# A change to a kernel

A Trainium2 kernel in raw Bass. Each change is traced through the code before it is run; then its result is given, and at the end why.

## The inputs

From the reference program:

~~~python
D_MODEL = 1024
BATCH = 1
SEQ = 512
DEPTH = 4
CHUNK = 64
N_MIXERS = 3
CONV_A_WIDTH = 31
CONV_C_WIDTH = 3
SGU_BLOCK = 128
SGU_HEADS = 8
SGU_WIDTH = 2 * D_MODEL
SGU_GROUP = SGU_WIDTH // SGU_HEADS
D_FF = -(-8 * D_MODEL // (3 * 256)) * 256
D_PLE = 256
ALPHA = (2 * DEPTH) ** 0.25
BETA = (8 * DEPTH) ** -0.25
LN_EPS = 1e-5
N_A = (DEPTH + 2) // 3
N_B = (DEPTH + 1) // 3
N_C = DEPTH // 3
kernel_name = "interleaved_conv_sgu_shortconv_deepnorm_trunk"
_drawn_inputs = setup_inputs
def setup_inputs(seed: int = 0) -> dict:
    key = jax.random.key(seed)
    ks = jax.random.split(key, 32)
    f32 = jnp.float32
    def nrm(k, shape, scale):
        return jax.random.normal(k, shape, f32) * scale
    D, E = D_MODEL, SGU_WIDTH
    return {
        "x": nrm(ks[0], (BATCH, SEQ, D), 1.0),
        "p": nrm(ks[1], (DEPTH, BATCH, SEQ, D_PLE), 1.0),
        "a_w_pw1": nrm(ks[2], (N_A, D, 2 * D), D ** -0.5),
        "a_b_pw1": nrm(ks[3], (N_A, 2 * D), 0.02),
        "a_w_dw": nrm(ks[4], (N_A, CONV_A_WIDTH, D), CONV_A_WIDTH ** -0.5),
        "a_b_dw": nrm(ks[5], (N_A, D), 0.02),
        "a_ln_g": 1.0 + nrm(ks[6], (N_A, D), 0.02),
        "a_ln_b": nrm(ks[7], (N_A, D), 0.02),
        "a_w_pw2": nrm(ks[8], (N_A, D, D), BETA * D ** -0.5),
        "b_w_in": nrm(ks[9], (N_B, D, 2 * E), D ** -0.5),
        "b_b_in": nrm(ks[10], (N_B, 2 * E), 0.02),
        "b_ln_g": 1.0 + nrm(ks[11], (N_B, E), 0.02),
        "b_ln_b": nrm(ks[12], (N_B, E), 0.02),
        "b_w_s": nrm(ks[13], (N_B, SGU_HEADS, SGU_BLOCK, SGU_BLOCK), SGU_BLOCK ** -0.5),
        "b_b_s": 1.0 + nrm(ks[14], (N_B, SGU_HEADS, SGU_BLOCK), 0.02),
        "b_w_out": nrm(ks[15], (N_B, E, D), BETA * E ** -0.5),
        "c_w_in": nrm(ks[16], (N_C, D, 3 * D), D ** -0.5),
        "c_w_conv": nrm(ks[17], (N_C, CONV_C_WIDTH, D), CONV_C_WIDTH ** -0.5),
        "c_w_out": nrm(ks[18], (N_C, D, D), BETA * D ** -0.5),
        "ln1_g": 1.0 + nrm(ks[19], (DEPTH, D), 0.02),
        "ln1_b": nrm(ks[20], (DEPTH, D), 0.02),
        "ln2_g": 1.0 + nrm(ks[21], (DEPTH, D), 0.02),
        "ln2_b": nrm(ks[22], (DEPTH, D), 0.02),
        "ffn_w_gate": nrm(ks[23], (DEPTH, D, D_FF), D ** -0.5),
        "ffn_w_up": nrm(ks[24], (DEPTH, D, D_FF), D ** -0.5),
        "ffn_w_down": nrm(ks[25], (DEPTH, D_FF, D), BETA * D_FF ** -0.5),
        "ple_w_gate": nrm(ks[26], (DEPTH, D, D), D ** -0.5),
        "ple_w_proj": nrm(ks[27], (DEPTH, D_PLE, D), D_PLE ** -0.5),
        "ple_norm_g": 1.0 + nrm(ks[28], (DEPTH, D), 0.02),
    }
def setup_inputs(seed=0):
    import zlib
    import numpy as np
    out = dict(_drawn_inputs(seed))
    spreads = {}
    factors = {'a_b_pw1': 8.0,
     'a_b_dw': 8.0,
     'a_ln_g': 54.896,
     'a_ln_b': 55.532,
     'b_b_in': 8.0,
     'b_ln_g': 64.0,
     'b_ln_b': 64.0,
     'b_b_s': 64.0,
     'ple_norm_g': 3.228,
     'ln1_g': 3.374,
     'ln1_b': 3.429,
     'ln2_g': 3.327,
     'ln2_b': 3.459}
    for name, (base, spread) in spreads.items():
        noise = np.random.default_rng([zlib.crc32(name.encode()), seed]).standard_normal(out[name].shape)
        drawn = base * np.exp(spread * noise) if base else spread * noise
        out[name] = __import__('jax').numpy.asarray(drawn.astype(out[name].dtype))
    for name, factor in factors.items():
        out[name] = (out[name] * factor).astype(out[name].dtype)
    return out
~~~

## The kernel

This version passes the check below. Parts that the changes do not touch are left out, as marked.

~~~python
from contextlib import ExitStack
import concourse.bass as bass
from concourse import mybir
ALU = mybir.AluOpType
ACT = mybir.ActivationFunctionType
F32 = mybir.dt.float32
F32R = mybir.dt.float32r
P = 128
BANK = 512
D_MODEL = 1024
SEQ = 512
DEPTH = 4
# ... lines 13 to 24 left out
SEGMENT = P
VECTOR_TAPS = 12
SEGMENTS = ((0, None), (1, None), (2, None), (3, None), (4, None), (5, 0), (5, 1))
WHOLE = 5
# ... lines 29 to 31 left out
LAST = len(SEGMENTS) - 1
Z_READY = 3 + len(SEGMENTS) - 2
SQ_READY = len(SEGMENTS) - 1
# ... lines 35 to 54 left out
PAIRS = D_FF // P - 2 * PLAIN
PAIR_UNITS = 2
SPLIT_AT = 2 * PLAIN
WORK = 3
class Group:
    def __init__(self, stage, index, g, unit, units, mark):
        self.stage, self.index, self.g, self.unit, self.units, self.mark = stage, index, g, unit, units, mark
        self.tail_g, self.whole = g, None
    def used(self, ku):
        return self.mark + ku + 1 if ku < self.units - 1 else self.end()
    def tile(self, j):
        return self.mark + self.units - 1 + j + 1
    def end(self):
        return self.mark + self.units - 1 + TILES
class Stage:
    def __init__(self, kind, layer, k_tiles):
        self.kind, self.layer, self.k_tiles = kind, layer, k_tiles
        self.groups = []
        self.src0 = self.gate0 = self.prod0 = self.norm = self.apply = self.out0 = None
def plan():
    stages, freed = [], {}
    at = {"unit": 0, "g": 0, "mark": 0, "x": DT, "gate": 0, "prod": 0, "halves": 0, "apply": 0, "whole": 0, "pair": 0}
    def stage(kind, layer, k_tiles, n_groups, source=DT, skip=None, first=0):
        s = Stage(kind, layer, k_tiles)
        s.src0 = at["x"] - source
        s.halves = at["halves"]
        s.gate0, s.prod0 = at["gate"], at["prod"]
        gated = kind in ("conv_in", "short_in", "ffn_in")
        for i in range(first, first + n_groups):
            at["g"] += i == skip
            grp = Group(s, i, at["g"], at["unit"], PAIR_UNITS if kind == "ffn_pairs" else k_tiles // UK, at["mark"])
            s.groups.append(grp)
            at["g"] += 1
            at["unit"] += grp.units
            at["mark"] = grp.end()
            if gated or kind == "ple_gate":
                at["gate"] += 1 if gated else 2
            if gated or kind == "short_gate":
                at["prod"] += 1
            if kind == "ffn_pairs":
                at["pair"] += 1
            freed[grp.g] = {
                "conv_in": ("prod_ready", at["prod"]), "short_in": ("prod_ready", at["prod"]),
                "ffn_in": ("prod_ready", at["prod"]), "ffn_pairs": ("pair_out", at["pair"]), "short_gate": ("prod_ready", at["prod"]),
                "ple_gate": ("gate_ready", at["gate"]), "ple_proj": ("proj_freed", 2 * layer + i + 1),
                "sgu_u": ("gelu_u", i + 1), "sgu_v": ("vsum_ready", i + 1),
                "mixer_out": (("y_ready", 2 * at["halves"] + 2), ("z_pair", 4 * at["halves"] + 4))[i % 2],
                "ffn_out": (("y_ready", 2 * at["halves"] + 2), ("z_pair", 4 * at["halves"] + 4))[i % 2],
            }[kind]
            if kind in ("mixer_out", "ffn_out") and i == 1 and grp.units > SKEW:
                grp.whole = at["whole"]
                grp.tail_g = at["g"]
                freed[grp.tail_g] = freed[grp.g]
                freed[grp.g] = "z_whole", 2 * grp.whole + 2
                at["whole"] += 1
                at["g"] += 1
        stages.append(s)
        return s
    def norm_halves(s):
        s.norm = at["halves"]
        at["halves"] += 1
        apply(s)
    def apply(s):
        s.apply = at["apply"]
        at["apply"] += 1
    def write(s, tiles=DT):
        s.out0 = at["x"]
        at["x"] += tiles
    for layer in range(DEPTH):
        width = DT
        if layer % 3 == 0:
            s = stage("conv_in", layer, DT, 4)
            s.taps_g = at["g"]
            for i in (LAST - 1, LAST):
                freed[s.taps_g + i % 2] = ("moved_low", len(SEGMENTS) * (layer // 3) + i + 1)
            at["g"] += 2
            apply(s)
        elif layer % 3 == 1:
            table_g = at["g"]
            freed[table_g] = ("rowsum_saved", 1)
            at["g"] += 1
            stage("sgu_v", layer, DT, 4).table_g = table_g
            s = stage("sgu_u", layer, DT, 4, skip=2)
            later = at["g"]
            s.mix_g = [s.groups[1].g + 1, later, later + 2, later + 4]
            for q, g in enumerate(s.mix_g):
                freed[g] = ("uf_ready", TILES * (q + 1))
            freed[later + 3] = ("gelu_u", 4)
            at["g"] += 5
            width = ET
            write(s, ET)
        else:
            stage("short_in", layer, DT, 4)
            write(stage("short_gate", layer, DT, 2))
        norm_halves(stage("mixer_out", layer, width, 2, source=width))
        stage("ffn_in", layer, DT, PLAIN)
        stage("ffn_pairs", layer, DT, PAIRS)
        stage("ffn_out", layer, FT, 1)
        stage("ple_proj", layer, D_PLE // P, 2)
        norm_halves(stage("ffn_out", layer, FT, 1, first=1))
        write(stage("ple_gate", layer, DT, 2))
    return stages, at, freed
ROW_LIST = [("ln1_g", DEPTH), ("ln1_b", DEPTH), ("ln2_g", DEPTH), ("ln2_b", DEPTH), ("ple_norm_g", DEPTH),
        ("a_b_pw1", 4), ("a_b_dw", 2), ("a_ln_g", 2), ("a_ln_b", 2),
        ("b_b_in", 4), ("b_ln_g", 2), ("b_ln_b", 2), ("a_w_dw", 2 * TAPS_A), ("c_w_conv", TAPS_C)]
ROW0 = {}
N_ROWS = 0
for _name, _n in ROW_LIST:
    ROW0[_name] = N_ROWS
    N_ROWS += _n * DT
ROW_TILES = -(-N_ROWS // P)
N_ROW_DMAS = sum((ROW0[_name] + _n * DT - 1) // P - ROW0[_name] // P + 1 for _name, _n in ROW_LIST)
def trunk(nc, ins, out):
    stages, totals, freed = plan()
    by_kind = {}
    for s in stages:
        by_kind[s.kind, s.layer] = s
    ctx = ExitStack()
    with ctx:
        base = [nc.sbuf_base]
        def sb(name, words, dt=F32):
            at = -(-base[0] // 32) * 32
            base[0] = at + 4 * words
            return nc.alloc_sbuf_tensor_at(name, [P, words], dt, offset=at), at
        def also(name, words, dt, at):
            return nc.alloc_sbuf_tensor_at(name, [P, words], dt, offset=at)
        raw, raw_at = sb("raw", RING * UK * BANK)
        w_lo = also("w_lo", RING * UK * BANK, F32R, raw_at)
        w_hi, hi_at = sb("w_hi", RING * UK * BANK, F32R)
        w_hi_f32 = also("w_hi_f32", RING * UK * BANK, F32, hi_at)
        xf, _ = sb("xf", DT * SEQ)
        sb("a_pad", A_SHIFT)
        a_hi, a_at = sb("a_hi", DT * SEQ, F32R)
        a_lo, _ = sb("a_lo", DT * SEQ, F32R)
        rep, _ = sb("rep", ROWS)
        sb("h_pad", ROWS - A_SHIFT)
        a_f32 = also("a_f32", 2 * DT * SEQ, F32, a_at)
        h_hi, h_at = sb("h_hi", FT * SEQ, F32R)
        h_lo, _ = sb("h_lo", FT * SEQ, F32R)
        h_f32 = also("h_f32", 2 * FT * SEQ, F32, h_at)
        tmp, tmp_at = sb("tmp", 6 * SEQ)
        sums_lo = also("sums_lo", 2 * SEQ, F32R, tmp_at + 4 * 4 * SEQ)
        mean, mean_at = sb("mean", SEQ)
        var, _ = sb("var", SEQ)
        mean_var = also("mean_var", 2 * SEQ, F32R, mean_at)
        pair_sums = also("pair_sums", 2 * SEQ, F32, mean_at)
        rstd, rstd_at = sb("rstd", SEQ)
        ysum = also("ysum", SEQ, F32R, rstd_at)
        prm, _ = sb("prm", ROW_TILES * P)
# ... lines 204 to 208 left out
        psum = ctx.enter_context(nc.psum_tensor("psum", [P, 8 * BANK], F32))
# ... lines 210 to 215 left out
        def tile3(t, m, n, width=SEQ):
            return tiles(t, m, n, width).rearrange("p (n s) -> p n s", n=n)
        def many(ap, n):
            return ap.rearrange("p (o w) -> p o w", o=1).broadcast_to([P, n, ap.shape[1]])
        def bank(g, j, n=1):
            b = (g % 2) * TILES + j
            return psum[:, b * BANK:(b + n) * BANK]
        def banks3(g, j, n):
            return bank(g, j, n).rearrange("p (n s) -> p n s", n=n)
        def hcol(ap, h):
            return ap[:, h * HALF:(h + 1) * HALF]
        def tile3h(t, m, n, h):
            return tile3(t, m, n)[:, :, h * HALF:(h + 1) * HALF]
        def pair_bank(g, q, h):
            return bank(g, 2 * h + q).rearrange("p (n s) -> p n s", n=2)
        def pair_banks(g, q):
            return bank(g, 0, TILES).rearrange("p (h q n s) -> p h q n s", h=2, q=2, n=2)[:, :, q]
        def by_tiles(grp):
            return grp.stage.kind in ("ffn_in", "ple_gate") and grp.index == 1
        def half_bank(s, h, i):
            if s.kind == "conv_in":
                return bank(s.taps_g + (LAST + 1 + h) % 2, 2 + i)
            return bank(s.groups[-1].tail_g + 1, 2 * h + i)
        def centre_bank(s, h):
            return bank(s.groups[-1].g + 1, 2 * h if s.kind == "mixer_out" and s.layer % 3 == 0 else h)
        def by_halves(t, m):
            return tiles(t, m, 2).rearrange("p (n h s) -> p h n s", n=2, h=2)
        def gate_lo(m):
            return (h_hi, DT + m) if m < 6 else (h_lo, DT + m - 6)
        def norm_lo(s, m):
            return gate_lo(m) if s.kind == "ffn_out" else (a_lo, m)
        def normed_tile(s, m):
            return (h_f32, CONV_Y + m) if s.kind == "conv_in" else (xf, m)
        def normed_pair(s, q, h):
            t, m = normed_tile(s, 2 * q)
            return tile3h(t, m, 2, h)
        def col(name, vec, m=0):
            c = ROW0[name] + vec * DT + m
            return prm[:, c:c + 1]
        HL = FT
        CONV_AT = 8 * SEQ
        CW = PAD + SEQ + 2
        conv_x = h_f32[:, CONV_AT:CONV_AT + DT * CW].rearrange("p (m s) -> p m s", m=DT)
        CONV_Y = HL + 8
        PROJ, PROJ_SQ = DT, 0
        V_BIAS, ROW_SUM, B_S, W_T, W_S = HL + 10, HL + 14, HL + 16, HL + 18, HL + 20
        def u_tile(f):
            return (8 + f, h_hi, 8 + f) if f < FT - 8 else (HL + 8 + f - (FT - 8), h_lo, 8 + f - (FT - 8))
        p_raw = tile3(a_f32, 2, 2).rearrange("p n s -> p (n s)")
        pt_hi, pt_lo = tiles(a_hi, 4, 2), tiles(a_hi, 6, 2)
        x_in = a_f32[:, 0:TT * D_MODEL]
        v = a_f32[:, 0:TT * SGU_WIDTH].rearrange("p (t e) -> p t e", t=TT)
        SPLIT_LOW = CONV_AT + DT * CW
        BLOCK_WORDS = BLOCKS * ROWS
        rep_pair = prm[:, ROW_TILES * P - PAIR_ROWS:ROW_TILES * P]
        assert N_ROWS + PAIR_ROWS <= ROW_TILES * P
        assert CW % PHASES == 0 and A_BLOCKS * BLOCK_WORDS <= 2 * DT * SEQ
        assert SPLIT_LOW + (TAPS_A + 2) * PAIR_ROWS <= HL * SEQ
        def by_phase(ap, n=PHASES):
            return ap.rearrange("p (v q) -> p q v", q=n)
        SPLIT_HIGH = (CONV_Y + DT) * SEQ
        assert SPLIT_HIGH + (len(QUADS) - 1) * CW <= 2 * FT * SEQ and A_BLOCKS * BLOCK_WORDS + CW <= 2 * DT * SEQ
        def n_phases(n):
            return PHASES if n < A_BLOCKS else 2
        def conv_phases(n):
            t, at = (a_f32, A_BLOCKS * BLOCK_WORDS) if n == 0 else (h_f32, SPLIT_HIGH + (n - 1) * CW)
            return t[:, at:at + CW].rearrange("p (q v) -> p q v", q=n_phases(n))
        def tap_blocks(n):
            if n < A_BLOCKS:
                return a_f32[:, n * BLOCK_WORDS:(n + 1) * BLOCK_WORDS]
            return h_f32[:, SPLIT_LOW:SPLIT_LOW + (TAPS_A + 2) * PAIR_ROWS]
        def rows(ap, r):
            return ap[r * ROWS:(r + 1) * ROWS]
        def segment_bank(s, i, r):
            return bank(s.taps_g + i % 2, r)[:, 0:SEGMENT]
        def moves(s, i, high):
            n, h = SEGMENTS[i]
            n_q, size, at = n_phases(n), P // n_phases(n), SEGMENT * (h or 0)
            y = by_phase(tiles(h_f32, CONV_Y + QUADS[n]), n_q)
            return [(y[r * size:(r + 1) * size, n_q - 1 - j, at:at + SEGMENT],
                     segment_bank(s, i, r)[j * size:(j + 1) * size])
                    for r in range(n_q // 2 * high, n_q // 2 * (high + 1)) for j in range(n_q)]
        def moved(s, i):
            return len(SEGMENTS) * (s.layer // 3) + i + 1
        def mean_bank(s):
            return bank(s.taps_g, 0, 2).rearrange("p (h s) -> p h s", h=2)[:, :, SEQ // PHASES:SEQ // PHASES + HALF]
        def square(m):
            return tiles(h_f32, m - TILES)
        def prm_taps(s):
            c = ROW0["a_w_dw"] + s.layer // 3 * TAPS_A * DT
            return prm[:, c:c + TAPS_A * DT]
        SUM_HI, SUM_LO = SPLIT_AT + 2, SPLIT_AT + 2 + 2 * TILES
        assert SUM_LO + 2 * TILES <= FT
        def token_sum(c):
            hi, lo = (tiles(h_hi, at + 2 * c, 2) for at in (SUM_HI, SUM_LO))
            return hi, lo
        def sum_f32(c):
            return tiles(h_f32, SUM_LO + 2 * c, 2).rearrange("p (n s) -> p n s", n=TILES)
        def piece(ap, i, n=1):
            return ap[:, i * HALF:(i + n) * HALF]
        def blocks2(ap):
            return ap.rearrange("p (n s) -> p n s", n=2)
        def pair_slots(u):
            s, n = pair_unit(u)
            first = s.groups[0].unit
            if n % WORK == 0:
                return mean_var[:, 0:3 * HALF], tiles(h_hi, SPLIT_AT, 2), sums_lo[:, :], tiles(tmp, 4, 2)
            slots = [(first + WORK * (n % WORK - 1) + i) % RING for i in range(WORK)]
            return hi_u[slots[0]][:, 0:3 * HALF], hi_u[slots[1]], hi_u[slots[2]], hi_f32[slots[2]]
        def pair_work(p):
            return tiles(tmp, 2 * (p % 2), 2)
        def every_other(ap, j):
            return ap.rearrange("p (i j s) -> p j i s", i=2, j=2)[:, j]
        MIX_FIRST = TILES
        MIX_SPLITS = (2 * TILES - 1, 3 * TILES - 1)
        def uf_hi(f):
            if f < MIX_FIRST:
                return tiles(h_lo, ROW_SUM - HL + f)
            return tiles(h_hi, f - MIX_FIRST) if f < MIX_FIRST + DT else tiles(h_lo, f - MIX_FIRST - DT)
        def following(s):
            return stages[stages.index(s) + 1]
        def lo_of_unit(u):
            return lo_ready, u + 1
        OUT_PARTS = ((0, 4), (4, 2), (6, 2))
        def out_sb(m0, n):
            half, c = m0 // TILES, m0 % TILES * P
            return tile3(a_f32, TT * half, TT)[:, :, c:c + n * P]
        def out_bank(m):
            return stages[-1].groups[0 if m < TILES + 2 else 1].g, m % TILES if m < TILES else m % 2
        def out_psum(m0, n, t0=0, n_t=TT):
            g, c = out_bank(m0)
            return bank(g, t0, n_t).rearrange("p (t d) -> p t d", t=n_t)[:, :, c * P:(c + n) * P]
        used, stage_of = [], []
        for s in stages:
            for grp in s.groups:
                used += [grp.used(ku) for ku in range(grp.units)]
                stage_of += [s] * grp.units
        def is_pair(u):
            return u < len(stage_of) and stage_of[u].kind == "ffn_pairs"
        def pair_unit(u):
            s = stage_of[u]
            return s, u - s.groups[0].unit
        def pair_count(u):
            s, n = pair_unit(u)
            return PAIR_UNITS * PAIRS * s.layer + n + 1
        def work_freed(u):
            s, n = pair_unit(u)
            if n >= WORK:
                return pe_done, used[u - WORK]
# ... lines 365 to 426 left out
        taps_done = sem("taps_done")
        moved_high = sem("moved_high")
        moved_low = sem("moved_low")
# ... lines 430 to 469 left out
        by_name = {"prod_ready": prod_ready, "gate_ready": gate_ready, "proj_freed": proj_freed, "gelu_u": gelu_u,
                   "vsum_ready": vsum_ready, "y_ready": y_ready, "z_pair": z_pair, "z_whole": z_whole, "z_ready": z_ready,
                   "moved_low": moved_low, "rowsum_saved": rowsum_saved, "uf_ready": uf_ready, "pair_out": pair_out}
# ... lines 473 to 608 left out
        def _(pe):
# ... lines 610 to 626 left out
            def take_half(g):
                if g >= 2:
                    name, count = freed[g - 2]
# ... lines 630 to 696 left out
            def centre(s):
                pe.wait_ge(moved_low, moved(s, CENTRE_IN - 1))
# ... lines 699 to 702 left out
            def conv_stats(s, h):
                pe.wait_ge(moved_high, moved(s, LAST - 1 + h))
# ... lines 705 to 710 left out
            def quad_tap(s, i, e):
                n = SEGMENTS[i][0]
                for r in range(PHASES):
                    moving = rows(conv_phases(n), r)[:, e % PHASES, e // PHASES:e // PHASES + SEGMENT]
# ... lines 715 to 717 left out
            def pair_tap(s, i, e):
                n, at = SEGMENTS[i][0], e // 2 + SEGMENT * SEGMENTS[i][1]
                for r in range(2):
                    own = slice(r * PAIR_ROWS, (r + 1) * PAIR_ROWS)
                    last = pe.matmul(segment_bank(s, i, r), tap_blocks(n)[own, e * PAIR_ROWS:e * PAIR_ROWS + P],
                                     conv_phases(n)[own, e % 2, at:at + SEGMENT], start=(e == 0), stop=(e == PAIR_STEPS - 1))
                return last
            def conv_taps(s):
                c = s.layer // 3
                pe.wait_ge(pe_done, s.groups[-1].end())
                for i, (n, h) in enumerate(SEGMENTS):
                    if i < 2:
                        take_half(s.taps_g + i)
                    else:
                        pe.wait_ge(moved_high, moved(s, i - 2))
                        pe.wait_ge(moved_low, moved(s, i - 2))
# ... lines 734 to 737 left out
                    for e in range(VECTOR_TAPS if n == 0 else 0, STEPS if h is None else PAIR_STEPS):
# ... lines 739 to 741 left out
                        if i == LAST and e == STATS_AT:
# ... lines 743 to 926 left out
            def embed(s):
                name, count = freed[s.groups[0].g - 1]
# ... lines 929 to 1006 left out
        def _(act):
# ... lines 1008 to 1060 left out
            def move(s, i, high):
                act.wait_ge(taps_done, moved(s, i))
                for y, out_of in moves(s, i, high):
                    last = act.copy(y, out_of)
                last.then_inc(moved_high if high else moved_low, 1)
# ... lines 1066 to 1076 left out
            def conv_half_square(s, i):
                m, h = QUADS[SEGMENTS[i][0]], SEGMENTS[i][1]
                act.wait_ge(z_ready, Z_READY * (s.layer // 3) + i + 2)
                act.activation(hcol(square(m), h), hcol(tiles(h_f32, CONV_Y + m), h), ACT.Square).then_inc(sq_ready, 1)
            def embed(s, k):
                act.wait_ge(pt_done, 2 * s.layer + k + 1)
                act.copy(tiles(pt_hi, k), bank(s.groups[0].g + 1, k)).then_inc(pt_hi_ready, 1)
            def half_centre(s, h):
                act.wait_ge(y_centred, 2 * s.norm + h + 1)
                act.activation(hcol(mean, h), hcol(centre_bank(s, h), 0), ACT.Copy, scale=2.0)\
                    .then_inc(centre_kept, 1)
            def half_first_squares(s, h):
                act.wait_ge(z_centred, 2 * s.norm + h + 1)
                act.activation(tile3h(tmp, 0, 4, h), tile3h(xf, 0, 4, h), ACT.Square).then_inc(sq_first, 1)
            def half_squares(s, h):
                act.wait_ge(first_summed, 2 * s.norm + h + 1)
                for q in range(2):
                    act.wait_ge(z_pair, 4 * s.norm + 2 * h + q + 1)
                    act.activation(tile3h(tmp, 2 * q, 2, h), tile3h(xf, TILES + 2 * q, 2, h), ACT.Square)\
                        .then_inc(sq_pair, 1)
            def half_moments(s, h):
                at = hcol(half_bank(s, h, 0), h if s.kind == "conv_in" else 0)
                act.wait_ge(half_stats, 2 * (2 * s.apply + h) + 1)
                act.activation(hcol(var, h), at, ACT.Square).then_inc(half_mean, 1)
                act.copy(hcol(mean, h), at).then_inc(half_mean, 1)
            def half_root(s, h):
                act.wait_ge(half_var, 2 * s.apply + h + 1)
                act.activation(hcol(var, h), hcol(var, h), ACT.Sqrt).then_inc(half_std, 1)
            def half_affine_pair(s, h, q):
                e = 2 * s.apply + h
                conv = s.kind == "conv_in"
                name, vec = {"conv_in": ("a_ln", s.layer // 3), "mixer_out": ("ln1", s.layer), "ffn_out": ("ln2", s.layer)}[s.kind]
                func = ACT.Silu if conv else ACT.Identity
                act.wait_ge(half_norm, TILES * e + q + 1)
                for m in (2 * q, 2 * q + 1):
                    t, i = normed_tile(s, m)
                    act.activation(hcol(tiles(a_hi, m), h), hcol(tiles(t, i), h), func,
                                   bias=col(name + "_b", vec, m), scale=col(name + "_g", vec, m))\
                        .then_inc(half_hi, 1)
                for m in (2 * q, 2 * q + 1):
                    t, i = normed_tile(s, m)
                    act.wait_ge(half_hi, DT * e + m + 1)
                    act.activation(hcol(tiles(t, i), h), hcol(tiles(t, i), h), func,
                                   bias=col(name + "_b", vec, m), scale=col(name + "_g", vec, m))\
                        .then_inc(half_affine, 1)
            def split_more(n=1):
                split_to(split_end[0] + n)
            def last_group(s):
                half_squares(s, 0)
                load_sqrt()
                half_moments(s, 0)
                if s.kind == "mixer_out" and s.layer % 3 == 0:
                    half_first_squares(s, 1)
                half_root(s, 0)
                split_more()
                half_affine_pair(s, 0, 0)
                half_affine_pair(s, 0, 1)
                split_more()
                half_affine_pair(s, 0, 2)
                half_affine_pair(s, 0, 3)
                half_squares(s, 1)
                split_more()
                half_moments(s, 1)
                half_root(s, 1)
                split_more()
                for q in range(TILES):
                    half_affine_pair(s, 1, q)
            def conv_norm(s):
                load_sqrt()
                move(s, LAST - 1, 1)
                conv_half_square(s, LAST - 1)
# ... lines 1148 to 1155 stand in the diff
                half_affine_pair(s, 0, 3)
                half_moments(s, 1)
                half_root(s, 1)
                for q in range(TILES):
                    half_affine_pair(s, 1, q)
            def hi_of(ready, count, out, tile):
                act.wait_ge(ready, count)
                act.copy(out, tile).then_inc(x_hi_ready, 1)
            def plain_gate(s, grp):
                act.wait_ge(pe_done, grp.tile(1))
                if grp.index == 0:
                    act.activation(by_halves(tmp, 2 * (grp.g % 2)), pair_banks(grp.g, 0), ACT.Silu).then_inc(gate_ready, 1)
                else:
                    act.activation(tiles(tmp, 2 * (grp.g % 2), 2), bank(grp.g, 0, 2), ACT.Silu).then_inc(gate_ready, 1)
            def plain_hi(s, grp):
                act.wait_ge(prod_ready, s.prod0 + grp.index + 1)
                act.copy(tiles(h_hi, 2 * grp.index, 2), tiles(h_f32, HL + 2 * grp.index, 2)).then_inc(prod_hi, 1)
            def pairs_first(s, p):
                act.wait_ge(pe_done, s.groups[p].end())
                if PAIRS * s.layer + p >= 2:
                    act.wait_ge(pair_prod, PAIRS * s.layer + p - 1)
                act.copy(piece(pair_work(p), 1), piece(bank(s.groups[p].g, 0), 0)).then_inc(pair_first, 1)
            def pairs_gate(s, p):
                act.wait_ge(pair_out, PAIRS * s.layer + p + 1)
                gate = tiles(pair_work(p), 1)
                act.activation(gate, gate, ACT.Silu, scale=-1.0).then_inc(pair_gate, 1)
            def ffn_in(s):
                pairs = following(s)
                u0 = pairs.groups[0].unit
                split_to(u0)
                for c in range(TILES):
                    act.wait_ge(token_sums, TILES * s.layer + c + 1)
                    act.copy(token_sum(c)[0], tiles(h_f32, SUM_LO + 2 * c, 2)).then_inc(token_hi, 1)
                pair_hi(u0)
                plain_gate(s, s.groups[0])
                plain_hi(s, s.groups[0])
                pair_hi(u0 + 1)
                plain_gate(s, s.groups[1])
                pair_hi(u0 + 2)
                plain_hi(s, s.groups[1])
            def ffn_pairs(s):
                u0, units = s.groups[0].unit, PAIR_UNITS * PAIRS
                for n in range(1, units):
                    if n % 2 == 0:
                        pairs_first(s, n // 2 - 1)
                    if n + WORK - 1 < units:
                        pair_hi(u0 + n + WORK - 1)
                    if n % 2 == 0:
                        pairs_gate(s, n // 2 - 1)
                split_to(u0 + units + WORK)
                pairs_first(s, PAIRS - 1)
                pairs_gate(s, PAIRS - 1)
            def hidden_split(s, ku):
                act.wait_ge(pe_done, s.groups[0].mark)
                act.wait_ge(pair_prod, PAIRS * s.layer + 2 * (ku - PLAIN) + 2)
                act.copy(tiles(h_hi, 2 * ku, 2), tiles(h_f32, HL + 2 * ku, 2)).then_inc(hidden_hi, 1)
            def epilogue(s, grp):
                g = grp.g
                if s.kind == "conv_in":
                    for i in range(2):
                        act.wait_ge(pe_done, grp.tile(2 + i))
                        ins_ = act.activation(tiles(tmp, 2 * (g % 2) + i), bank(g, 2 + i), ACT.Sigmoid,
                                              bias=col("a_b_pw1", 2 * (s.layer // 3) + 1, 2 * grp.index + i))
                        own.add(ins_) if i == 0 else ins_.then_inc(gate_ready, 1)
                    if grp.index == 3:
                        act.wait_ge(pe_done, s.groups[-1].end())
                        conv_by_phase(s, 4)
                        conv_by_phase(s, 5)
                        split_more(AHEAD)
                        for i in range(2):
                            move(s, i, 1)
                            move(s, i, 0)
                        move(s, 2, 0)
# ... lines 1229 to 1231 left out
                        move(s, 3, 1)
                        conv_square(s, 4)
                        move(s, 4, 1)
# ... lines 1235 to 1356 left out
        def _(dve):
# ... lines 1358 to 1443 left out
            def wait_moved(s, i):
                dve.wait_ge(moved_high, moved(s, i))
                dve.wait_ge(moved_low, moved(s, i))
# ... lines 1447 to 1450 left out
            def move(s, i, high):
                dve.wait_ge(taps_done, moved(s, i))
                for y, out_of in moves(s, i, high):
                    last = dve.tensor_copy(y, out_of)
                last.then_inc(moved_high if high else moved_low, 1)
# ... lines 1456 to 1460 left out
                        own.add(dve.tensor_scalar(y, x, w, None, ALU.mult))
                    else:
                        own.add(dve.scalar_tensor_tensor(y, x, w, y, ALU.mult, ALU.add))
            def centre_sum(s):
                own.settle()
                wait_moved(s, 0)
                for i in range(2):
                    own.add(dve.tensor_tensor(conv_tile(QUADS[0]), conv_tile(QUADS[0]), tiles(tmp, 4 + i), ALU.add))
                    own.settle()
                wait_moved(s, 1)
                for m in range(2):
                    own.add(dve.scalar_tensor_tensor(tiles(tmp, 4 + m), conv_tile(2 + m), conv_bias(s, 2 + m), conv_tile(m),
                                                     ALU.add, ALU.add))
                own.settle()
                dve.tensor_tensor(ysum[:, :], tiles(tmp, 4), tiles(tmp, 5), ALU.add).then_inc(ysum_ready, 1)
            def make_blocks(s, n):
                edge, pattern = (PHASES - 1, rep[:, :]) if n < A_BLOCKS else (1, rep_pair)
                width = pattern.shape[1]
                blocks = tap_blocks(n).rearrange("p (k s) -> p k s", s=width)
                dve.wait_ge(const_ready, 7 + PHASES)
                first = VECTOR_TAPS if n == 0 else 0
                own.add(dve.memset(blocks[:, first:first + edge], 0.0))
                own.add(dve.memset(blocks[:, TAPS_A + edge:TAPS_A + 2 * edge], 0.0))
                count = TAPS_A - first
                taps = prm_taps(s).rearrange("p (k m) -> p k m", m=DT)[:, first:TAPS_A, QUADS[n]:QUADS[n] + 1]
                dve.tensor_tensor(blocks[:, edge + first:edge + TAPS_A], many(pattern, count),
                                  taps.broadcast_to([P, count, width]), ALU.mult).then_inc(blocks_made, 1)
            def place_centred(s, m, h=None):
                part = (lambda ap: ap) if h is None else (lambda ap: hcol(ap, h))
                y = part(conv_tile(m))
                dve.scalar_tensor_tensor(y, y, conv_bias(s, m), part(mean[:, :]), ALU.add, ALU.subtract).then_inc(z_ready, 1)
            def conv_sums_of(s):
                c = s.layer // 3
                z0 = Z_READY * c
                sum_sq, sum_z, both = tiles(tmp, 4), tiles(tmp, 5), tiles(tmp, 4, 2)
                move(s, 2, 1)
                dve.wait_ge(centre_saved, c + 1)
                dve.tensor_tensor(three(conv_tile(0, 2), 2), three(conv_tile(0, 2), 2), many(mean[:, :], 2), ALU.subtract)\
                   .then_inc(z_ready, 1)
                place_centred(s, 2)
                place_centred(s, 3)
                wait_moved(s, 2)
                place_centred(s, 4)
                move(s, 3, 0)
                dve.wait_ge(z_ready, z0 + 3)
                own.add(dve.tensor_tensor(both, conv_tile(0, 2), conv_tile(2, 2), ALU.add))
                own.settle()
                own.add(dve.tensor_tensor(sum_z, sum_sq, sum_z, ALU.add))
                wait_moved(s, 3)
                place_centred(s, 5)
                dve.wait_ge(sq_ready, SQ_READY * c + 1)
                own.add(dve.tensor_tensor(tiles(tmp, 0, 2), tiles(tmp, 0, 2), tiles(tmp, 2, 2), ALU.add))
                dve.wait_ge(z_ready, z0 + 4)
                own.settle(back=1)
                own.add(dve.tensor_tensor(sum_z, sum_z, conv_tile(4), ALU.add))
                own.settle(back=1)
                own.add(dve.tensor_tensor(sum_sq, tiles(tmp, 0), tiles(tmp, 1), ALU.add))
                dve.wait_ge(z_ready, z0 + 5)
                own.settle(back=1)
                own.add(dve.tensor_tensor(sum_z, sum_z, conv_tile(5), ALU.add))
                dve.wait_ge(sq_ready, SQ_READY * c + 2)
                own.settle(back=1)
                own.add(dve.tensor_tensor(sum_sq, sum_sq, square(4), ALU.add))
                move(s, 4, 0)
                wait_moved(s, 4)
                place_centred(s, 6)
                dve.wait_ge(sq_ready, SQ_READY * c + 3)
                own.settle()
                own.add(dve.tensor_tensor(sum_sq, sum_sq, square(5), ALU.add))
                dve.wait_ge(z_ready, z0 + 6)
                own.add(dve.tensor_tensor(sum_z, sum_z, conv_tile(6), ALU.add))
# ... lines 1532 to 1539 stand in the diff
                c, m, h = s.layer // 3, QUADS[SEGMENTS[i][0]], SEGMENTS[i][1]
                dve.wait_ge(z_ready, Z_READY * c + i + 2)
                own.settle()
                ins_ = dve.tensor_tensor(hcol(tiles(tmp, 5), h), hcol(tiles(tmp, 5), h), hcol(conv_tile(m), h), ALU.add)
                ins_.then_inc(conv_sums, 1)
            def add_half_square(s, i):
                c, m, h = s.layer // 3, QUADS[SEGMENTS[i][0]], SEGMENTS[i][1]
                dve.wait_ge(sq_ready, SQ_READY * c + i)
                own.settle()
# ... lines 1549 to 1567 stand in the diff
                half_scale(s, 1, 0)
                for q in range(1, TILES):
                    half_scale(s, 1, q)
                    half_lo_pair(s, 1, q - 1)
                half_lo_pair(s, 1, 3)
            def enter_half(s, grp, h):
                for q in range(2):
                    if h == 0:
                        dve.wait_ge(enter_done, TILES * (s.layer // 3) + 2 * q + 2)
                    else:
                        dve.wait_ge(pe_done, grp.tile(2 * q + 1))
                    z = tile3h(xf, 2 * q, 2, h)
                    own.add(dve.scalar_tensor_tensor(z, z, ALPHA, pair_bank(grp.g, q, h), ALU.mult, ALU.add))
                own.settle()
                own.add(dve.tensor_tensor(tile3h(tmp, 4, 2, h), tile3h(xf, 0, 2, h), tile3h(xf, 2, 2, h), ALU.add))
                own.settle()
                dve.tensor_tensor(hcol(ysum, h), hcol(tiles(tmp, 4), h), hcol(tiles(tmp, 5), h), ALU.add)\
                   .then_inc(y_ready, 1)
            def last_enter(s, grp):
                for q in range(2):
                    dve.wait_ge(pe_done, grp.tile(2 * q + 1))
                    z = tiles(xf, 2 * q, 2)
                    own.add(dve.scalar_tensor_tensor(z, z, ALPHA, bank(grp.g, 2 * q, 2), ALU.mult, ALU.add))
                own.settle()
                for h in range(2):
                    own.add(dve.tensor_tensor(tile3h(tmp, 4, 2, h), tile3h(xf, 0, 2, h), tile3h(xf, 2, 2, h), ALU.add))
                    own.settle()
                    dve.tensor_tensor(hcol(ysum, h), hcol(tiles(tmp, 4), h), hcol(tiles(tmp, 5), h), ALU.add)\
                       .then_inc(y_ready, 1)
            def half_centre(s, h):
                dve.wait_ge(centre_kept, 2 * s.norm + h + 1)
                z = tile3h(xf, 0, 4, h)
                dve.tensor_tensor(z, z, many(hcol(mean, h), 4), ALU.subtract).then_inc(z_centred, 1)
                z = tile3h(xf, 4, 4, h)
                own.add(dve.scalar_tensor_tensor(z, z, ALPHA, many(hcol(mean, h), 4), ALU.mult, ALU.subtract))
            def half_first_sums(s, h):
                dve.wait_ge(z_centred, 2 * s.norm + h + 1)
                own.add(dve.tensor_tensor(tile3h(tmp, 4, 2, h), tile3h(xf, 0, 2, h), tile3h(xf, 2, 2, h), ALU.add))
                own.settle()
                t4, t5 = hcol(tiles(tmp, 4), h), hcol(tiles(tmp, 5), h)
                own.add(dve.tensor_tensor(t5, t4, t5, ALU.add))
                dve.wait_ge(sq_first, 2 * s.norm + h + 1)
                own.add(dve.tensor_tensor(tile3h(tmp, 0, 2, h), tile3h(tmp, 0, 2, h), tile3h(tmp, 2, 2, h), ALU.add))
                own.settle()
                dve.tensor_tensor(t4, hcol(tiles(tmp, 0), h), hcol(tiles(tmp, 1), h), ALU.add)\
                   .then_inc(first_summed, 1)
            def half_evict(s, grp, h):
                own.settle()
                for q in range(2):
                    if h == 0:
                        dve.wait_ge(half_done, TILES * s.norm + 2 * q + 2)
                    else:
                        dve.wait_ge(pe_done, grp.tile(2 * q + 1))
                    z = tile3h(xf, TILES + 2 * q, 2, h)
                    dve.tensor_tensor(z, pair_bank(grp.tail_g, q, h), z, ALU.add).then_inc(z_pair, 1)
            def half_sums_of(s, h):
                n = s.norm
                t4, t5 = hcol(tiles(tmp, 4), h), hcol(tiles(tmp, 5), h)
                dve.wait_ge(first_summed, 2 * n + h + 1)
                for j in range(TILES if h == 0 else 0):
                    dve.wait_ge(z_pair, 4 * n + 2 * h + j // 2 + 1)
                    own.settle()
                    ins_ = dve.tensor_tensor(t5, t5, hcol(tiles(xf, TILES + j), h), ALU.add)
                    own.add(ins_) if j < 3 else ins_.then_inc(half_sums, 1)
                if h == 1:
                    dve.wait_ge(z_pair, 4 * n + 4)
                    dve.tensor_tensor(tile3h(pair_sums, 0, 2, h), tile3h(xf, TILES, 2, h), tile3h(xf, TILES + 2, 2, h), ALU.add)\
                       .then_inc(z_added, 1)
                dve.wait_ge(sq_pair, 4 * n + 2 * h + 2)
                own.add(dve.tensor_tensor(tile3h(tmp, 0, 2, h), tile3h(tmp, 0, 2, h), tile3h(tmp, 2, 2, h), ALU.add))
                own.settle()
# ... lines 1639 to 2052 left out
~~~

## The check

Each version is built for the chip and then run in the instruction-level simulator with its race detector on. The run must end, and the outputs must be finite and agree with the reference within bounds. A version can fail by a data race, a semaphore race, a deadlock, NaN or inf, wrong values, a read of memory that it has not written, or a refusal by the build. The simulator fills memory that was never written with NaN and refuses most reads of bytes that still belong to an earlier tile.

## Change 1, to the kernel above

~~~diff
--- before.py
+++ after.py
@@ -1148,8 +1148,8 @@
                 half_moments(s, 0)
                 half_root(s, 0)
                 load_silu()
+                half_affine_pair(s, 0, 0)
                 move(s, LAST, 1)
-                half_affine_pair(s, 0, 0)
                 half_affine_pair(s, 0, 1)
                 conv_half_square(s, LAST)
                 half_affine_pair(s, 0, 2)
@@ -1532,8 +1532,7 @@
                 dve.wait_ge(sq_ready, SQ_READY * c + 4)
                 own.settle(back=1)
                 own.add(dve.tensor_tensor(sum_sq, sum_sq, square(6), ALU.add))
-            def move_half(s, i):
-                move(s, i, 0)
+            def place_half(s, i):
                 wait_moved(s, i)
                 place_centred(s, QUADS[SEGMENTS[i][0]], SEGMENTS[i][1])
             def add_half(s, i):
@@ -1549,19 +1548,21 @@
                 ins_ = dve.tensor_tensor(hcol(tiles(tmp, 4), h), hcol(tiles(tmp, 4), h), hcol(square(m), h), ALU.add)
                 ins_.then_inc(conv_sums, 1)
             def conv_norm(s):
-                move_half(s, 5)
-                add_half(s, 5)
-                add_half_square(s, 5)
+                move(s, LAST - 1, 0)
+                place_half(s, LAST - 1)
+                add_half(s, LAST - 1)
+                add_half_square(s, LAST - 1)
                 half_root(s, 0)
                 half_scale(s, 0, 0)
                 half_scale(s, 0, 1)
-                move_half(s, 6)
-                add_half(s, 6)
+                move(s, LAST, 0)
                 half_lo_pair(s, 0, 0)
                 half_scale(s, 0, 2)
+                place_half(s, LAST)
+                add_half(s, LAST)
                 half_lo_pair(s, 0, 1)
                 half_scale(s, 0, 3)
-                add_half_square(s, 6)
+                add_half_square(s, LAST)
                 half_lo_pair(s, 0, 2)
                 half_lo_pair(s, 0, 3)
                 half_root(s, 1)
~~~

### Trace

1. The diff, in order.
   - Hunk 1, ScalarE `conv_norm`: `half_affine_pair(s, 0, 0)` now precedes `move(s, LAST, 1)`. It touches `half_norm`, `half_hi`, `half_affine`, `taps_done`, `moved_high`, `a_hi` tiles 0 and 1 (half 0), conv tiles 0, 1 and `QUADS[5]`, and the PSUM bank `r` = 1 of segment 6.
   - Hunk 2, VectorE: `move_half` becomes `place_half`, without the `move(s, i, 0)`.
   - Hunk 3, VectorE `conv_norm`: explicit `move(s, LAST - 1, 0)` and `move(s, LAST, 0)`. `place_half(s, LAST)` and `add_half(s, LAST)` come after `half_lo_pair(s, 0, 0)` and `half_scale(s, 0, 2)`. Literals 5 and 6 become `LAST - 1` and `LAST`.

2. Constants. `SEGMENTS` has 7 entries, so `LAST` = 6 and `LAST - 1` = 5, the old literals. `Z_READY` = 3 + 7 - 2 = 8 and `SQ_READY` = 6. Both renamed calls keep their arguments. Is any user of `move_half` left behind? The printed code has only the two calls that were replaced.

3. Are the low moves still made once each? `move(s, 5, 0)` raises `moved_low` to 6 and `move(s, 6, 0)` raises it to 7 (first conv layer). Both are on VectorE, in that order, and VectorE waits for `moved_low` >= 6 inside `place_half(s, 5)` before it can raise it to 7. The second conv layer adds 7 to each. The count and the incrementing engine for each value are unchanged.

4. The `z_ready` count. The pair of tiles gives 1, tiles 2 to 6 bring it to 6, half 5 gives 7 and half 6 gives 8. `add_half` waits for `i + 2`, so 7 and 8. `conv_half_square` waits for the same. `sq_ready` is waited for at `c*6 + i`, 5 and 6. `conv_sums` still rises in the order add 5, square 5, add 6, square 6, so the statistics receive the same four increments.

5. Can the two queues lock? ScalarE: affine(0,0) waits for `half_norm` 1, raised presumably by `half_scale(s, 0, 0)` (body not printed; old order had the same pair). On VectorE that stands before `move(s, 6, 0)`. ScalarE's `move(s, 6, 1)` waits for `taps_done` 7, which needs only TensorE to finish segment 6. TensorE runs `conv_stats` inside it at `e == STATS_AT`; half-0 sums come from `add_half_square(s, 5)`, earlier on VectorE. No return edge exists.

6. The later part of the same check. VectorE `half_lo_pair(s, 0, 0)` can need only affine(0,0), now issued even earlier. `place_half(s, 6)` needs `moved_high` 7, from ScalarE's `move(s, 6, 1)`, which stands before affine(0,1) and needs from VectorE only work that stands before `place_half(s, 6)` there. ScalarE's `conv_half_square(s, 6)` waits for `z_ready` 8. Before raising it VectorE runs only `half_lo_pair(s, 0, 0)` and `half_scale(s, 0, 2)`; neither needs affine(0,1) or later by their indices. `half_lo_pair(s, 0, 1)` needs affine(0,1), issued before the square on ScalarE. `add_half_square(s, 6)` follows, and affine(0,2) waits only for `half_scale(s, 0, 2)`. No cycle.

7. Data order of the split move. The low move writes partitions 0 to 63 of tile `QUADS[5]`, columns of half 1; ScalarE writes partitions 64 to 127. `place_half` then reads both on VectorE. The Trainium skill's Vector engine page says queue order does not make a same-engine read after write safe. `wait_moved(s, i)` stands first in `place_half` and waits for both completion counts, so that holds.

8. Is `mean` half 1 still the centre when `place_centred(..., 1)` reads it? `half_moments(s, 0)` writes `hcol(mean, 0)` only. `half_moments(s, 1)` waits for the first of the second statistics, which follows `conv_sums` 3, after `place_half(s, 6)`. The half-1 centre is intact.

9. `add_half(s, 6)` writes `tmp` 5 half 1; the operations it moved behind work on half 0. It waits for `z_ready` 8 and calls `own.settle()` before reading. `add_half_square(s, 6)` settles again and writes `tmp` 4 half 1. Bodies of `half_scale` and `half_lo_pair` are left out, but their arguments name half 0.

10. The early affine writes `a_hi` tiles 0 and 1 before `taps_done` 7. Does segment 6 still read `a_f32`? Segment 6 has n = 5 and two phases. `n_phases` gives 2 only for n >= `A_BLOCKS`, so `tap_blocks(5)` is `h_f32[:, SPLIT_LOW:...]`, and `conv_phases(5)` lies at `SPLIT_HIGH + 4*CW` in `h_f32`. The users of `a_f32` are segments 0 to 4. They precede the centred sums and first statistics on which `half_norm` 1 depends.

11. The affine also rewrites conv tiles 0 and 1, from `CONV_Y` = `HL + 8`. The tap blocks end before `HL * SEQ` by the assert, and the phases begin at `(CONV_Y + DT) * SEQ`. TensorE's running taps therefore read other bytes.

12. PSUM of segment 6. `segment_bank(s, 6, r)` is `bank(taps_g, r)`, r = 0 for VectorE and r = 1 for ScalarE, so the concurrent reads hit different banks. `half_bank(s, 0, i)` is `bank(taps_g + 1, 2 + i)` and half 1 uses `bank(taps_g, 2 + i)`. No engine pair shares a bank here.

13. Bank 1 of `taps_g` on reuse is the delicate place. The next group of that half waits only for `("moved_low", 7)`, raised by VectorE, while ScalarE may still be reading bank 1. Formerly `half_hi` 1 also implied that ScalarE's move had been issued earlier; now it does not. Can TensorE write bank 1 with a `mixer_out` half-0 product too soon? `conv_stats(s, 1)` has `pe.wait_ge(moved_high, moved(s, LAST - 1 + h))`, which is 7 for h = 1. If it precedes the mixer's matmuls, the bank is covered. Its call site is left out, so the printed lines do not place it.

14. Even with a later call site, filling the half-0 product needs the other `a_hi` tiles. Affine(0,1) follows `move(s, 6, 1)` on ScalarE, but a first unit needing tiles 0 and 1 would not wait for it. This remains a possible hole resting on an unseen order, not a finding.

15. Operands and instructions are otherwise unchanged, so no new build rule arises. `move` uses a copy, which the skill's ScalarE page says is in every table set, so running it under the Silu set stays valid.

16. Weighing: no deadlock, count error or overwritten operand was found. The riskiest access is ScalarE's later read of `bank(taps_g, 1)` against the mixer's first write, closed by the `moved_high` wait of 7 in `conv_stats(s, 1)` provided it comes first. The forecast is a pass, with a data race as the main alternative.

Verdict before the run: it passes the check (chance of passing: 77 in 100).

### Result

The version failed with a data race.

~~~text
PsumBankConflict: PSUM bank conflict (core 0): PE WRITE(psum) and the earlier Activation READ(psum) both use PSUM bank 1, partitions 0-31, and nothing orders them: the earlier instruction is Activation instruction #125 and engine PE is only synchronized with Activation instructions through #121.
Prior Instruction I-19877 : ACT TensorCopy wait:S[taps_done]>=7 out=[dt.float32@h_f32_62_set+1460993:[[22528, 64], [2, 128]]] in=[dt.float32@psum_set+512:[[4096, 64], [1, 128]]] 
Current Instruction I-2723 :  PE Matmult out=[dt.float32@psum_set+512:[[4096, 128], [1, 256]]] in=[dt.float32r@a_hi_55_set:[[4096, 128], [1, 256]], dt.float32r@w_lo_50_set+4352:[[6144, 128], [1, 128]]] start_tensor_calc=True stop_tensor_calc=False tile_size=(128, 128) tile_position=(0, 0) 
~~~

## Trying a fix

Step 13 named this hole: PE's write to PSUM bank 1 meets the ScalarE move of segment 6, instruction #125 behind `taps_done` 7, while PE is synchronized only through #121. `take_half` must wait for `moved_high` beside `moved_low`, which also covers segment 5's entry, `freed[s.taps_g + 1]`.

~~~diff
--- before.py
+++ after.py
@@ -628,4 +628,6 @@
                 if g >= 2:
                     name, count = freed[g - 2]
+                    if name == "moved_low":
+                        pe.wait_ge(moved_high, count)
                     pe.wait_ge(by_name[name], count)
                 elif g == 1:
~~~

Both moves of segment 6 now end before the next group takes its banks. `moved_high` 7 needs `taps_done` 7 and `half_norm` 1, both of which rest on work issued before the mixer, so no cycle appears; the second conv layer waits for 14. The early affine stays. The main risk is that the mixer takes its banks without `take_half`, or that a later fault was hidden. A pass is likely. Chance of passing: 86 in 100.

The patched version passed the check.

The run bears out the missing wait: it passes with `half_affine_pair(s, 0, 0)` still early, on the simulator, not on a chip. That the mixer calls `take_half`, and that `half_scale` raises `half_norm`, rested on left-out lines. The patch cures the fault. It gives up one overlap: products for bank 0 now wait for ScalarE's read of bank 1 too. Segment 5's added wait was not tested alone.

## Why change 1 failed

A half of the PSUM banks that two engines empty is free as a whole only when both have finished. The entry `freed[s.taps_g + i % 2]` names `moved_low` alone. Before the change, ScalarE's queue supplied the rest: its high move stood ahead of `half_affine_pair(s, 0, 0)`, so the `half_hi` count for the first operands implied that read.

On a chip, the Trainium skill's PSUM page makes such an overlap a collision error with wrong data.

The trace in hindsight. Step 13 found the exact pair and left open whether the `moved_high` wait in `conv_stats(s, 1)` stands before the mixer's matmuls, which nothing printed says. Step 14 conceded that a first unit needing tiles 0 and 1 would escape, yet filed it as no finding. Step 16 rested the forecast on the same unproved order.

The printed code argued against that order. Second statistics presumably need `add_half_square(s, LAST)`, late on VectorE, while `half_done` and `enter_half` with `h == 0` show mixer work handled by halves. `conv_stats(s, 0)` asks only for `moved_high` 6.

Step 12's "No engine pair shares a bank here" compared only the two movers and the statistics, leaving out the next tenant until step 13. The counts in steps 3 and 4 hold.

To carry over. When an instruction that signals a consumer is moved ahead of a PSUM read on the same queue, check whether that signal was the only thing ordering the read before the bank's next writer. A group of banks evicted by two engines needs cover for both, and a freeing count raised by one engine says nothing of the other's read unless the raising engine was already synchronized with that read.
